# A change to a kernel

A Trainium2 kernel in Tile for eight cores. Each change is traced through the code before it is run; then its result is given, and at the end why.

## The inputs

From the reference program:

~~~python
D_MODEL = 1024
BATCH = 1
SEQ = 256
DEPTH = 1
RET_HEADS = 8
RET_DK = 64
RET_DV = 128
RET_CHUNK = 128
DIFF_HEADS = 8
DIFF_DK = 64
DIFF_DV = 2 * DIFF_DK
Q_BLOCK = 128
EPS = 1e-6
RET_QK = RET_HEADS * RET_DK
RET_V = RET_HEADS * RET_DV
DIFF_QK = DIFF_HEADS * 2 * DIFF_DK
DIFF_V = DIFF_HEADS * DIFF_DV
IN_SPLITS = (RET_QK, RET_QK, RET_V, RET_V, DIFF_QK, DIFF_QK, DIFF_V, DIFF_V, D_MODEL, D_MODEL)
N_IN = 2 * RET_QK + 2 * RET_V + 2 * DIFF_QK + 2 * DIFF_V + 2 * D_MODEL
DEPTH_2 = 2
N_A = DEPTH_2 // 2
N_B = DEPTH_2 - N_A
N_HEADS = 16
HEAD_DIM = D_MODEL // N_HEADS
D_FF = 2816
CONV_WIDTH = 31
RMS_EPS = 1e-6
LN_EPS = 1e-5
HALF_STEP = 0.5
_drawn_inputs = setup_float32
def setup_float32(seed=0):
    out = dict(first_inputs(seed))
    for name, value in second_inputs(seed + 1).items():
        if name != "x":
            out[name + "_2"] = value
    return out
def setup_float32(seed=0):
    import zlib
    import numpy as np
    out = dict(_drawn_inputs(seed))
    spreads = {}
    factors = {'ret_norm_g': 8.0,
     'diff_q_norm_g': 8.0,
     'diff_k_norm_g': 8.0,
     'diff_lq1': 200.0,
     'diff_lk1': 46.352,
     'diff_lq2': 8.0,
     'diff_lk2': 8.0,
     'diff_sub_norm_g': 8.0,
     'ffn1_norm_2': 5.305,
     'mix_norm_2': 4.666,
     'ffn2_norm_2': 6.256,
     'conv_b_pw1_2': 32.222,
     'conv_b_dw_2': 22.959,
     'conv_ln_g_2': 19.764,
     'conv_ln_b_2': 39.9,
     'conv_b_pw2_2': 28.198,
     'kv_norm_2': 18.5,
     'final_norm_2': 25.778}
    for name, (base, spread) in spreads.items():
        noise = np.random.default_rng([zlib.crc32(name.encode()), seed]).standard_normal(out[name].shape)
        drawn = base * np.exp(spread * noise) if base else spread * noise
        out[name] = __import__('jax').numpy.asarray(drawn.astype(out[name].dtype))
    for name, factor in factors.items():
        out[name] = (out[name] * factor).astype(out[name].dtype)
    return out
def setup_inputs():
    return {k: jnp.asarray(v).astype(jnp.bfloat16) for k, v in setup_float32(0).items()}
~~~

## The kernel

This version passes the check below. Parts that the changes do not touch are left out, as marked.

~~~python
import math
import ml_dtypes
import numpy as np
import concourse.bass as bass
from concourse import mybir
ALL = ("core_a", "core_b", "hbm")
BF = mybir.dt.bfloat16
F16 = mybir.dt.float16
F32 = mybir.dt.float32
OP = mybir.AluOpType
AF = mybir.ActivationFunctionType
AX = mybir.AxisListType
GROUPS = [list(range(8))]
def input_shard_spec():
    return {
# ... lines 16 to 26 left out
        "conv_w_dw_2": (None, None, ALL),
        "conv_b_dw_2": (None, ALL),
        "conv_ln_g_2": (None, ALL),
        "conv_ln_b_2": (None, ALL),
        "conv_w_pw2_2": (None, ALL, None),
        "attn_w_q_2": (None, None, ALL),
        "attn_w_o_2": (None, ALL, None),
    }
# ... lines 35 to 45 stand in the diff
        lg = math.log1p(-(2.0 ** (-5.0 - h)))
        d = (p[None, :] - p[:, None]).astype(np.float64)
        rtab[h, :, 0:128] = np.exp((d + 128) * lg) * 0.125
        rtab[h, :, 128:256] = np.where(d >= 0, np.exp(np.maximum(d, 0) * lg), 0.0) * 0.125
        slope = 2.0 ** (-(h + 1))
        e = (p[:, None] - p[None, :]).astype(np.float64)
# ... lines 52 to 61 stand in the diff
    V, S, T, G = nc.vector, nc.scalar, nc.tensor, nc.gpsimd
    consts_np, rtab_np, btab_np = _tables()
    d_const = nc.inline_tensor(consts_np, name="ktab_const")
    d_rtab = nc.inline_tensor(rtab_np, name="ktab_ret")
# ... lines 66 to 71 left out
    ):
        def W(shape, dt, name):
            return wp.tile(shape, dt, name=name)
        ov_next = [0, 0]
        def O(shape, dt, name, late=0):
            size = int(np.prod(shape[1:])) * mybir.dt.size(dt)
            off = ov_next[late]
            ov_next[late] = off + (size + 31) // 32 * 32
            return ov.tile(shape, dt, name=name, offset=off)
        def psA(shape, dt=F32):
            return pp.tile(shape, dt, name="psA", tag="A", bufs=3)
        def psB(shape, dt=F32):
            return pp.tile(shape, dt, name="psB", tag="B", bufs=3)
# ... lines 85 to 121 stand in the diff
                out=tile_ap,
                in_=src[:, bass.ds(pid * mul + off, n)].rearrange("(k p) c -> p k c", p=128),
            )
        w_qk_r = O([128, 8, 128], BF, "w_qk_r")
        w_qkd = O([128, 8, 256], BF, "w_qkd")
        w_v = O([128, 8, 256], BF, "w_v")
        w_gt = O([128, 8, 256], BF, "w_gt")
        w_mg = O([128, 8, 256], BF, "w_mg")
# ... lines 130 to 140 left out
        for t in range(2):
            nc.sync.dma_start(out=xo[16 * t:16 * t + 16, :], in_=ins["x"][0, bass.ds(pid * 16 + 128 * t, 16), :])
        wcols(w_gt[:, :, 0:128], w_in[0], 2048, 128)
        wcols(w_gt[:, :, 128:256], w_in[0], 6144, 128)
        wcols(w_mg[:, :, 0:128], w_in[0], 7168, 128)
        wcols(w_mg[:, :, 128:256], w_in[0], 8192, 128)
        w_ro = O([128, 8, 128], BF, "w_ro")
        w_do = O([128, 8, 128], BF, "w_do")
        nc.sync.dma_start(out=w_ro[:], in_=ins["ret_w_o"][0].rearrange("(k p) c -> p k c", p=128))
# ... lines 150 to 217 stand in the diff
            h = sp.tile(shape, F32, name="rsh" + tag)
            a = sp.tile(shape, F32, name="rsa" + tag)
            V.tensor_scalar(a[:].bitcast(I32), v.bitcast(I32), 1, None, op0=OP.logical_shift_right)
# ... lines 221 to 228 stand in the diff
        for t in range(2):
            V.scalar_tensor_tensor(junk[:], xt[:, t, :], 1.0, xt[:, t, :], op0=OP.mult, op1=OP.mult, accum_out=ss[:, t:t + 1])
        hi = O([128, 8, 256], F16, "hi")
        lo = O([128, 8, 256], F16, "lo")
        for c4 in range(2):
            xp = psA([128, 4, 256], BF)
            for c in range(4):
                for t in range(2):
# ... lines 237 to 244 stand in the diff
        V.tensor_copy(rtok[:], var1[:])
        rsqrt_(rtok[:], [128, 2], "x")
        epsv = W([128, 2], F32, "epsv")
        V.tensor_scalar(epsv[:], var1[:], 64e-6, None, op0=OP.mult)
        dg = W([128, 2, 128], F32, "dg")
        for t in range(2):
            V.tensor_scalar(dg[:, t, :], identb, rtok[:, t:t + 1], None, op0=OP.mult)
        ssb = psC([128, 256])
        T.matmul(ssb[:], lhsT=ones32[:], rhs=dg[:].rearrange("p t c -> p (t c)"), start=True, stop=True)
        rstd1 = W([128, 256], F32, "rstd1")
        V.tensor_copy(rstd1[:], ssb[:])
        xres = [W([128, 8, 16], F32, f"xres{t}") for t in range(2)]
        xop = psC([128, 8, 32], BF)
        for c in range(8):
# ... lines 259 to 267 stand in the diff
            for rhs in rhs_list:
                for c in range(8):
                    T.matmul(ps, lhsT=w[:, c, cols], rhs=rhs[:, c, :], start=(i == 0), stop=(i == n - 1))
                    i += 1
        full = slice(0, 128)
        qkh = W([128, 2, 256], F16, "qkh")
        qkl = W([128, 2, 256], F16, "qkl")
        zqk, rq = [], []
        for t in range(2):
# ... lines 277 to 285 left out
            V.tensor_reduce(rr[:], sq[:], axis=AX.X, op=OP.add)
            V.tensor_scalar(rr[:], rr[:], epsv[:, t:t + 1], None, op0=OP.add)
            rsqrt_(rr[:], [128, 4], "q")
            zn = sp.tile([128, 4, 64], F32, name="zn")
            V.tensor_tensor(zn[:], pz[:].rearrange("p (a b) -> p a b", b=64), rr[:].unsqueeze(2).to_broadcast([128, 4, 64]), op=OP.mult)
            pzt = psB([128, 2, 128])
# ... lines 292 to 298 stand in the diff
        proj(pr[:], w_qk_r, full, [hi])
        qr = W([64, 256], F16, "qr")
        kr = W([64, 256], F16, "kr")
        V.tensor_tensor(qr[:], pr[0:64, :], rstd1[0:64, :], op=OP.mult)
        V.tensor_tensor(kr[:], pr[64:128, :], rstd1[64:128, :], op=OP.mult)
        vv = W([128, 2, 256], F16, "vv")
        for t in range(2):
            pv = psA([128, 256])
            for c in range(8):
# ... lines 308 to 329 stand in the diff
            shared.append(t)
# ... lines 331 to 387 stand in the diff
                for m in range(3):
                    mw = 128 if m < 2 else 96
                    pg = psA([128, 2, 128])
# ... lines 391 to 401 stand in the diff
                pe = sp.tile([128, 2, 256], F16, name="pe")
                sums = sp.tile([128, 2], F32, name="sums")
                nm = sp.tile([128, 2], F32, name="nm")
                for j in range(2):
                    rows = slice(64 * j, 64 * j + 64)
                    s_ = psB([128, 256])
                    T.matmul(s_[:, 0:kw], lhsT=identb, rhs=btab[:, 256 - kw:256], start=True, stop=False)
# ... lines 409 to 420 left out
                pt = psC([128, 2, 128], F16)
# ... lines 422 to 429 left out
                po = psA([128, 2, 128])
                for b in range(t + 1):
                    T.matmul(po[:, 0, :], lhsT=vv[:, b, 0:128], rhs=sc[:, b, :], start=(b == 0), stop=(b == t))
                for b in range(t + 1):
                    T.matmul(po[:, 1, :], lhsT=vv[:, b, 128:256], rhs=aT[:, b, :], start=(b == 0), stop=(b == t))
                o2 = sp.tile([128, 2, 128], BF, name="o2")
                S.activation(o2[:], po[:], AF.Square)
                pn = psC([128, 2, 128])
                T.matmul(pn[:].rearrange("p a b -> p (a b)"), lhsT=onesb[:], rhs=o2[:].rearrange("p a b -> p (a b)"), start=True, stop=True)
# ... lines 439 to 445 stand in the diff
                    V.scalar_tensor_tensor(o16[:, j, :], po[:, j, :], gcol[:, j:j + 1], rn[:, j, :], op0=OP.mult, op1=OP.mult)
                xchg(ago[t], o16[:].rearrange("p a b -> p (a b)"), repeat="R p f -> S p R f")
            def block1b(t):
                q0 = 128 * t
                py = psA([128, 2, 128])
# ... lines 451 to 466 stand in the diff
            wf["ffn2", 1] = load_ffn("ffn2", 1)
            for t in range(2):
                ffn("ffn1", 0, 1, t, agb[0][t], [(R_MIX, agb[1][t])])
            glu = W([128, 286], F16, "glu")
            V.memset(glu[:, 0:30], 0.0)
            def conv(t):
                ag = agb[1][t]
                pg = psA([128, 2, 128])
# ... lines 475 to 484 stand in the diff
                    T.matmul(pc[:], lhsT=diag[:, j, :], rhs=glu[:, 128 * t + j:128 * t + j + 128], start=(j == 0), stop=(j == 30))
# ... lines 486 to 501 stand in the diff
                rsqrt_(ab2[:, 0:1], [128, 1], "l")
                V.scalar_tensor_tensor(ab2[:, 1:2], ms[:, 0:1], -1.0, ab2[:, 0:1], op0=OP.mult, op1=OP.mult)
                dl = sp.tile([128, 2, 128], F32, name="dl")
                for j in range(2):
                    V.tensor_scalar(dl[:, j, :], identb, ab2[:, j:j + 1], None, op0=OP.mult)
                pb = psC([128, 2, 128])
                T.matmul(pb[:].rearrange("p a b -> p (a b)"), lhsT=ones32[:], rhs=dl[:].rearrange("p a b -> p (a b)"), start=True, stop=True)
                dd = sp.tile([128, 128], F32, name="dd")
                V.tensor_tensor(dd[:], pb[:, 0, :], cs[:, 0, :], op=OP.mult)
                V.tensor_tensor(dd[:], pb[:, 1, :], dd[:], op=OP.add)
                ac = sp.tile([128, 128], F16, name="ac")
                S.activation(ac[:], dd[:], AF.Silu, bias=col(R_LNB), scale=col(R_LNG))
                reduce_stage(2, t, [(ac[:], w_p2)], 1.0, [(R_F2, agb[2][t])], bias=True)
            for t in range(2):
# ... lines 516 to 536 stand in the diff
            def attn(t):
                nb = t + 1
                ag = agb[4][t]
                pq_ = psA([128, 128])
# ... lines 541 to 589 stand in the diff
                        out=out[0, 128 * t:128 * t + 128, 128 * c:128 * c + 128].rearrange("(r s) p -> s r p", s=16),
                        in_=ot[16 * c:16 * c + 16, :, :],
                    )
~~~

## The check

Each version is built for the chip and then run in the instruction-level simulator with its race detector on. The run must end, and the outputs must be finite and agree with the reference within bounds. A version can fail by a data race, a semaphore race, a deadlock, NaN or inf, wrong values, a read of memory that it has not written, or a refusal by the build. The simulator fills memory that was never written with NaN and refuses most reads of bytes that still belong to an earlier tile. Tile gives a tile its slot at its first write; tiles of one tag take their slots in the order in which the code first writes them, while other ready work may be reordered; a deadlock over slots is found when the kernel is built.

## Change 1, to the kernel above

~~~diff
--- before.py
+++ after.py
@@ -35,11 +35,10 @@
 def _tables():
     p = np.arange(128)
     ident = np.eye(128)
-    upper = (p[:, None] > p[None, :]).astype(np.float64)
-    maskz = np.where(p[:, None] >= p[None, :], -1e30, 0.0)
+    rev = np.eye(128)[::-1]
+    maskr = np.where(127 - p[None, :] >= p[:, None], -1e30, 0.0)
     sel = (p[:, None] % 16 == np.arange(16)[None, :]).astype(np.float64)
-    blk = (p[:, None] // 64 == p[None, :] // 64).astype(np.float64)
-    consts = np.concatenate([ident, upper, maskz, blk, sel], 1).astype(ml_dtypes.bfloat16)
+    consts = np.concatenate([ident, rev, maskr, sel], 1).astype(ml_dtypes.bfloat16)
     rtab = np.zeros((8, 128, 256), np.float16)
     btab = np.zeros((8, 128, 256), ml_dtypes.bfloat16)
     for h in range(8):
@@ -52,10 +51,11 @@
         btab[h, :, 0:128] = (-slope * (e + 128)).astype(ml_dtypes.bfloat16)
         btab[h, :, 128:256] = np.where(e >= 0, -slope * e, -1e30).astype(ml_dtypes.bfloat16)
     return consts, rtab, btab
-R_NORM, R_F1, R_MIX, R_F2, R_KV, R_FIN, R_BP2 = 0, 8, 24, 40, 56, 64, 72
-R_RET, R_SUB, R_BA, R_BG, R_BDW, R_LNG, R_LNB, R_QG, R_KG, R_LQ, R_LK, R_DW = (
-    80, 81, 82, 83, 84, 85, 86, 87, 88, 89, 90, 91)
-NV = 122
+R_RET, R_SUB, R_QG, R_KG, R_LQ, R_LK = range(6)
+NE = 6
+R_DW, R_F1, R_MIX, R_F2, R_KV, R_FIN, R_BP2, R_BDW, R_LNG, R_LNB, R_BA, R_BG = (
+    0, 31, 47, 63, 79, 87, 95, 103, 104, 105, 106, 107)
+NV = 108
 def kernel(tc, ins, outs):
     nc = tc.nc
     out = outs[0]
@@ -85,37 +85,35 @@
         def psC(shape, dt=F32):
             return pp.tile(shape, dt, name="psC", tag="C", bufs=2)
         pid = nc.sync.partition_id()
+        cst = W([128, 400], BF, "cst")
+        nc.scalar.dma_start(out=cst[:], in_=d_const[:, :])
         xt = O([128, 2, 1024], BF, "xt")
         for t in range(2):
-            nc.sync.dma_start(out=xt[:, t, :], in_=ins["x"][0, 128 * t:128 * t + 128, :])
-        cst = W([128, 528], BF, "cst")
-        nc.sync.dma_start(out=cst[:], in_=d_const[:, :])
-        vec = W([128, 128], BF, "vec")
-        def vrow(r, n, src, eng=nc.scalar):
-            eng.dma_start(out=vec[r:r + n, :], in_=src)
-        V.memset(vec[:], 0.0)
-        vrow(R_NORM, 8, ins["norm_g"][0].rearrange("(k p) -> k p", p=128))
+            nc.scalar.dma_start(out=xt[:, t, :], in_=ins["x"][0, 128 * t:128 * t + 128, :])
+        vecn = W([8, 128], BF, "vecn")
+        nc.scalar.dma_start(out=vecn[:], in_=ins["norm_g"][0].rearrange("(k p) -> k p", p=128))
+        vece = W([NE, 128], BF, "vece")
+        vec = W([NV, 128], BF, "vec")
+        def vrow(tile_, r, n, src, eng=nc.gpsimd, cols=slice(0, 128)):
+            eng.dma_start(out=tile_[r:r + n, cols], in_=src)
         for off in (0, 64):
-            nc.scalar.dma_start(out=vec[R_QG:R_QG + 1, off:off + 64], in_=ins["diff_q_norm_g"][:, :])
-            nc.scalar.dma_start(out=vec[R_KG:R_KG + 1, off:off + 64], in_=ins["diff_k_norm_g"][:, :])
-        nc.scalar.dma_start(out=vec[R_LQ:R_LQ + 1, 0:64], in_=ins["diff_lq1"][:, :])
-        nc.scalar.dma_start(out=vec[R_LQ:R_LQ + 1, 64:128], in_=ins["diff_lq2"][:, :])
-        nc.scalar.dma_start(out=vec[R_LK:R_LK + 1, 0:64], in_=ins["diff_lk1"][:, :])
-        nc.scalar.dma_start(out=vec[R_LK:R_LK + 1, 64:128], in_=ins["diff_lk2"][:, :])
-        vrow(R_RET, 1, ins["ret_norm_g"][:, :])
-        vrow(R_SUB, 1, ins["diff_sub_norm_g"][:, :])
-        vrow(R_F1, 16, ins["ffn1_norm_2"][:, :].rearrange("l (k p) -> (l k) p", p=128))
-        vrow(R_MIX, 16, ins["mix_norm_2"][:, :].rearrange("l (k p) -> (l k) p", p=128))
-        vrow(R_F2, 16, ins["ffn2_norm_2"][:, :].rearrange("l (k p) -> (l k) p", p=128))
-        vrow(R_KV, 8, ins["kv_norm_2"][:].rearrange("(k p) -> k p", p=128))
-        vrow(R_FIN, 8, ins["final_norm_2"][:].rearrange("(k p) -> k p", p=128))
-        vrow(R_BP2, 8, ins["conv_b_pw2_2"][0].rearrange("(k p) -> k p", p=128))
-        vrow(R_BDW, 1, ins["conv_b_dw_2"][:, :])
-        vrow(R_LNG, 1, ins["conv_ln_g_2"][:, :])
-        vrow(R_LNB, 1, ins["conv_ln_b_2"][:, :])
-        vrow(R_DW, 31, ins["conv_w_dw_2"][0])
-        vrow(R_BA, 1, ins["conv_b_pw1_2"][:, bass.ds(pid * 128, 128)], nc.sync)
-        vrow(R_BG, 1, ins["conv_b_pw1_2"][:, bass.ds(pid * 128 + 1024, 128)], nc.sync)
+            c_ = slice(off, off + 64)
+            vrow(vece, R_QG, 1, ins["diff_q_norm_g"][:, :], cols=c_)
+            vrow(vece, R_KG, 1, ins["diff_k_norm_g"][:, :], cols=c_)
+            vrow(vece, R_LQ, 1, ins["diff_lq2" if off else "diff_lq1"][:, :], cols=c_)
+            vrow(vece, R_LK, 1, ins["diff_lk2" if off else "diff_lk1"][:, :], cols=c_)
+        vrow(vece, R_RET, 1, ins["ret_norm_g"][:, :])
+        vrow(vece, R_SUB, 1, ins["diff_sub_norm_g"][:, :])
+        vrow(vec, R_DW, 31, ins["conv_w_dw_2"][0])
+        vrow(vec, R_F1, 16, ins["ffn1_norm_2"][:, :].rearrange("l (k p) -> (l k) p", p=128))
+        vrow(vec, R_MIX, 16, ins["mix_norm_2"][:, :].rearrange("l (k p) -> (l k) p", p=128))
+        vrow(vec, R_F2, 16, ins["ffn2_norm_2"][:, :].rearrange("l (k p) -> (l k) p", p=128))
+        vrow(vec, R_KV, 8, ins["kv_norm_2"][:].rearrange("(k p) -> k p", p=128))
+        vrow(vec, R_FIN, 8, ins["final_norm_2"][:].rearrange("(k p) -> k p", p=128))
+        vrow(vec, R_BP2, 8, ins["conv_b_pw2_2"][0].rearrange("(k p) -> k p", p=128))
+        vrow(vec, R_BDW, 1, ins["conv_b_dw_2"][:, :])
+        vrow(vec, R_LNG, 1, ins["conv_ln_g_2"][:, :])
+        vrow(vec, R_LNB, 1, ins["conv_ln_b_2"][:, :])
         w_in = ins["w_in"]
         def wcols(tile_ap, src, off, n, mul=128):
             nc.sync.dma_start(
@@ -150,68 +148,81 @@
         nc.sync.dma_start(out=w_do[:], in_=ins["diff_w_o"][0].rearrange("(k p) c -> p k c", p=128))
         w_out = W([128, 1024], BF, "w_out")
         nc.sync.dma_start(out=w_out[:], in_=ins["w_out"][0])
-        def load_ffn(nm, i):
+        vrow(vec, R_BA, 1, ins["conv_b_pw1_2"][:, bass.ds(pid * 128, 128)], nc.sync)
+        vrow(vec, R_BG, 1, ins["conv_b_pw1_2"][:, bass.ds(pid * 128 + 1024, 128)], nc.sync)
+        pending = []
+        def later(dst, src):
+            pending.append((dst, src))
+        def release(after=None):
+            if pending:
+                dst, src = pending.pop(0)
+                ld = nc.sync.dma_start(out=dst, in_=src)
+                if after is not None:
+                    tc.add_manual_dep(
+                        ld.ins,
+                        after.ins.name,
+                        mybir.DependencyInfo(mybir.DependencyClass.Sync, mybir.DependencyReason.DATA),
+                        reason="load behind an exchange",
+                    )
+        def load_ffn(nm, i, n0=0):
             mk = (lambda *a: O(*a, late=1)) if i else W
             wg = mk([128, 8, 352], BF, f"wg_{nm}{i}")
             wu = mk([128, 8, 352], BF, f"wu_{nm}{i}")
             wd = mk([128, 3, 1024], BF, f"wd_{nm}{i}")
-            nc.sync.dma_start(out=wg[:], in_=ins[f"{nm}_w_gate_2"][i].rearrange("(k p) c -> p k c", p=128))
-            nc.sync.dma_start(out=wu[:], in_=ins[f"{nm}_w_up_2"][i].rearrange("(k p) c -> p k c", p=128))
-            nc.sync.dma_start(out=wd[:, 0:2, :], in_=ins[f"{nm}_w_down_2"][i, 0:256, :].rearrange("(k p) c -> p k c", p=128))
-            nc.sync.dma_start(out=wd[0:96, 2, :], in_=ins[f"{nm}_w_down_2"][i, 256:352, :])
+            for w_, src in ((wg, ins[f"{nm}_w_gate_2"]), (wu, ins[f"{nm}_w_up_2"])):
+                for k in range(2):
+                    later(w_[:, 4 * k:4 * k + 4, :], src[i, 512 * k:512 * k + 512, :].rearrange("(k p) c -> p k c", p=128))
+            later(wd[:, 0:2, :], ins[f"{nm}_w_down_2"][i, 0:256, :].rearrange("(k p) c -> p k c", p=128))
+            later(wd[0:96, 2, :], ins[f"{nm}_w_down_2"][i, 256:352, :])
+            for _ in range(n0):
+                release()
             return wg, wu, wd
         wf = {}
-        wf["ffn1", 0] = load_ffn("ffn1", 0)
+        wf["ffn1", 0] = load_ffn("ffn1", 0, 4)
+        def latercols(dst, src, off, n):
+            later(dst, src[:, bass.ds(pid * n + off, n)].rearrange("(k p) c -> p k c", p=128))
         w_pa = W([128, 8, 128], BF, "w_pa")
         w_pg = W([128, 8, 128], BF, "w_pg")
-        wcols(w_pa[:], ins["conv_w_pw1_2"][0], 0, 128)
-        wcols(w_pg[:], ins["conv_w_pw1_2"][0], 1024, 128)
+        latercols(w_pa[:], ins["conv_w_pw1_2"][0], 0, 128)
+        latercols(w_pg[:], ins["conv_w_pw1_2"][0], 1024, 128)
         w_p2 = W([128, 1024], BF, "w_p2")
-        nc.sync.dma_start(out=w_p2[:], in_=ins["conv_w_pw2_2"][0])
+        later(w_p2[:], ins["conv_w_pw2_2"][0])
         wf["ffn2", 0] = load_ffn("ffn2", 0)
         w_k = W([128, 8, 128], BF, "w_k")
         w_vv = W([128, 8, 128], BF, "w_vv")
-        wcols(w_k[:], ins["w_kv_2"], 0, 128)
-        wcols(w_vv[:], ins["w_kv_2"], 1024, 128)
+        latercols(w_k[:], ins["w_kv_2"], 0, 128)
+        latercols(w_vv[:], ins["w_kv_2"], 1024, 128)
         w_q = W([128, 8, 128], BF, "w_q")
-        nc.sync.dma_start(out=w_q[:], in_=ins["attn_w_q_2"][0].rearrange("(k p) c -> p k c", p=128))
+        later(w_q[:], ins["attn_w_q_2"][0].rearrange("(k p) c -> p k c", p=128))
         w_ao = W([128, 1024], BF, "w_ao")
-        nc.sync.dma_start(out=w_ao[:], in_=ins["attn_w_o_2"][0])
+        later(w_ao[:], ins["attn_w_o_2"][0])
         identb = cst[:, 0:128]
-        upper = cst[:, 128:256]
-        maskz = cst[:, 256:384]
-        sel = cst[:, 512:528]
+        rev = cst[:, 128:256]
+        maskr = cst[:, 256:384]
+        sel = cst[:, 384:400]
+        nc.scalar.preload_act_table_set("natural_log_exp_and_others")
         ident16 = W([128, 128], F16, "ident16")
+        rev16 = W([128, 128], F16, "rev16")
         ident32 = W([128, 128], F32, "ident32")
         V.tensor_copy(ident32[:], identb)
         V.tensor_copy(ident16[:], identb)
+        V.tensor_copy(rev16[:], rev)
         ones32 = W([128, 128], F32, "ones32")
         onesb = W([128, 128], BF, "onesb")
+        zeros = W([128, 256], F32, "zeros")
         V.memset(ones32[:], 1.0)
         V.memset(onesb[:], 1.0)
-        vps = psC([128, 128], BF)
-        T.transpose(vps[:, 0:NV], vec[0:NV, :], identb[0:NV, 0:NV])
+        V.memset(zeros[:], 0.0)
+        gn = W([128, 8], F32, "gn")
+        vc0 = W([128, NE], F32, "vc0")
         vc = W([128, NV], F32, "vc")
-        V.tensor_copy(vc[:], vps[:, 0:NV])
+        def vcol(dst, src, n):
+            vps = psC([128, 128], BF)
+            T.transpose(vps[:, 0:n], src[0:n, :], identb[0:n, 0:n])
+            V.tensor_copy(dst[:], vps[:, 0:n])
+        vcol(gn, vecn, 8)
         def col(r, n=1):
             return vc[:, r:r + n]
-        nc.scalar.preload_act_table_set("natural_log_exp_and_others")
-        lp = W([128, 4], F32, "lp")
-        V.memset(lp[:], 0.0)
-        V.tensor_mul(lp[0:64, 0:1], vc[0:64, R_LQ:R_LQ + 1], vc[0:64, R_LK:R_LK + 1])
-        V.tensor_mul(lp[64:128, 1:2], vc[64:128, R_LQ:R_LQ + 1], vc[64:128, R_LK:R_LK + 1])
-        lps = psC([128, 2])
-        T.matmul(lps[:], lhsT=ones32[:], rhs=lp[:, 0:2], start=True, stop=True)
-        S.activation(lp[:, 2:4], lps[:], AF.Exp)
-        lam = W([128, 1], F32, "lam")
-        V.scalar_tensor_tensor(lam[:], lp[:, 2:3], 0.2, lp[:, 3:4], op0=OP.add, op1=OP.subtract)
-        g32 = W([128, NV], F32, "g32")
-        V.tensor_scalar(g32[:], vc[:], 32.0, None, op0=OP.mult)
-        gcol = W([128, 8], F32, "gcol")
-        V.tensor_scalar(gcol[:, 0:1], col(R_RET), math.sqrt(128.0), None, op0=OP.mult)
-        V.tensor_scalar(gcol[:, 1:2], col(R_SUB), 0.8 * math.sqrt(128.0), None, op0=OP.mult)
-        V.tensor_scalar(gcol[:, 2:3], col(R_KG), 8.0, None, op0=OP.mult)
-        V.tensor_scalar(gcol[:, 3:4], col(R_BG), 0.5, None, op0=OP.mult)
         I32 = mybir.dt.int32
         def rsqrt_(v, shape, tag):
             y = sp.tile(shape, F32, name="rsy" + tag)
@@ -221,8 +232,11 @@
             V.tensor_scalar(y[:].bitcast(I32), a[:].bitcast(I32), -1.0, float(0x5F3759DF), op0=OP.mult, op1=OP.add)
             V.tensor_scalar(h[:], v, -0.5, None, op0=OP.mult)
             for it in range(2):
-                V.tensor_tensor(a[:], y[:], y[:], op=OP.mult)
-                V.tensor_tensor(a[:], a[:], h[:], op=OP.mult)
+                if shape[1] == 1:
+                    V.scalar_tensor_tensor(a[:], y[:], h[:], y[:], op0=OP.mult, op1=OP.mult)
+                else:
+                    V.tensor_tensor(a[:], y[:], y[:], op=OP.mult)
+                    V.tensor_tensor(a[:], a[:], h[:], op=OP.mult)
                 V.scalar_tensor_tensor(y[:] if it == 0 else v, a[:], 1.5, y[:], op0=OP.add, op1=OP.mult)
         ss = W([128, 2], F32, "ss")
         junk = W([128, 1024], BF, "junk")
@@ -237,8 +251,8 @@
                     T.transpose(xp[:, c, 128 * t:128 * t + 128], xt[:, t, 128 * (4 * c4 + c):128 * (4 * c4 + c) + 128], identb)
             for c in range(4):
                 k = 4 * c4 + c
-                S.activation(hi[:, k, :], xp[:, c, :], AF.Copy, scale=col(R_NORM + k))
-                V.scalar_tensor_tensor(lo[:, k, :], xp[:, c, :], col(R_NORM + k), hi[:, k, :], op0=OP.mult, op1=OP.subtract)
+                S.activation(hi[:, k, :], xp[:, c, :], AF.Copy, scale=gn[:, k:k + 1])
+                V.scalar_tensor_tensor(lo[:, k, :], xp[:, c, :], gn[:, k:k + 1], hi[:, k, :], op0=OP.mult, op1=OP.subtract)
         var1 = W([128, 2], F32, "var1")
         V.tensor_scalar(var1[:], ss[:], 1.0 / 1024, 1e-6, op0=OP.mult, op1=OP.add)
         rtok = W([128, 2], F32, "rtok")
@@ -259,9 +273,20 @@
             T.transpose(xop[:, c, :], xo[:, 128 * c:128 * c + 128], identb[0:32, 0:32])
         for t in range(2):
             V.tensor_copy(xres[t][:], xop[:, :, 16 * t:16 * t + 16])
-        diag = W([128, 31, 128], BF, "diag")
-        for j in range(31):
-            G.tensor_scalar(diag[:, j, :], identb, vc[:, R_DW + j:R_DW + j + 1], 0.5, op0=OP.mult, op1=OP.mult)
+        vcol(vc0, vece, NE)
+        lp = W([128, 4], F32, "lp")
+        V.memset(lp[:], 0.0)
+        V.tensor_mul(lp[0:64, 0:1], vc0[0:64, R_LQ:R_LQ + 1], vc0[0:64, R_LK:R_LK + 1])
+        V.tensor_mul(lp[64:128, 1:2], vc0[64:128, R_LQ:R_LQ + 1], vc0[64:128, R_LK:R_LK + 1])
+        lps = psC([128, 2])
+        T.matmul(lps[:], lhsT=ones32[:], rhs=lp[:, 0:2], start=True, stop=True)
+        S.activation(lp[:, 2:4], lps[:], AF.Exp)
+        lam = W([128, 1], F32, "lam")
+        V.scalar_tensor_tensor(lam[:], lp[:, 2:3], 0.2, lp[:, 3:4], op0=OP.add, op1=OP.subtract)
+        gcol = W([128, 8], F32, "gcol")
+        V.tensor_scalar(gcol[:, 0:1], vc0[:, R_RET:R_RET + 1], math.sqrt(128.0), None, op0=OP.mult)
+        V.tensor_scalar(gcol[:, 1:2], vc0[:, R_SUB:R_SUB + 1], 0.8 * math.sqrt(128.0), None, op0=OP.mult)
+        V.tensor_scalar(gcol[:, 2:3], vc0[:, R_KG:R_KG + 1], 8.0, None, op0=OP.mult)
         def proj(ps, w, cols, rhs_list):
             n = len(rhs_list) * 8
             i = 0
@@ -292,7 +317,7 @@
             for j in range(2):
                 T.transpose(pzt[:, j, :], zn[:, 2 * j:2 * j + 2, :].rearrange("p a b -> p (a b)"), ident32[:])
             cols = slice(128 * t, 128 * t + 128)
-            for j, g_ in enumerate((col(R_QG), gcol[:, 2:3])):
+            for j, g_ in enumerate((vc0[:, R_QG:R_QG + 1], gcol[:, 2:3])):
                 S.activation(qkh[:, j, cols], pzt[:, j, :], AF.Copy, scale=g_)
                 V.scalar_tensor_tensor(qkl[:, j, cols], pzt[:, j, :], g_, qkh[:, j, cols], op0=OP.mult, op1=OP.subtract)
         pr = psA([128, 256])
@@ -308,22 +333,27 @@
                 T.matmul(pv[:], lhsT=hi[:, c, 128 * t:128 * t + 128], rhs=w_v[:, c, :], start=(c == 0), stop=(c == 7))
             S.activation(vv[:, t, :], pv[:], AF.Copy, scale=rtok[:, t:t + 1])
         sg = W([128, 2, 256], F32, "sg")
-        mgz = W([128, 2, 256], F32, "mgz")
-        for j in range(2):
-            pg = psA([128, 256])
-            proj(pg[:], w_gt, slice(128 * j, 128 * j + 128), [hi])
-            gg = sp.tile([128, 256], F32, name="gg")
-            V.tensor_tensor(gg[:], pg[:], rstd1[:], op=OP.mult)
-            tg = sp.tile([128, 256], F32, name="tg")
-            V.tensor_scalar(tg[:], gg[:], -80.0, None, op0=OP.max)
-            S.activation(tg[:], tg[:], AF.Exp, scale=-1.0)
-            S.activation(tg[:], tg[:], AF.Ln, bias=1.0)
-            S.activation(tg[:], tg[:], AF.Exp, scale=-1.0)
-            V.tensor_tensor(sg[:, j, :], tg[:], gg[:], op=OP.mult)
-        for j in range(2):
-            pg = psA([128, 256])
-            proj(pg[:], w_mg, slice(128 * j, 128 * j + 128), [hi])
-            V.tensor_tensor(mgz[:, j, :], pg[:], rstd1[:], op=OP.mult)
+        mgs = W([128, 2, 256], F32, "mgs")
+        for w_, dst in ((w_gt, sg), (w_mg, mgs)):
+            for j in range(2):
+                pg = psA([128, 256])
+                proj(pg[:], w_, slice(128 * j, 128 * j + 128), [hi])
+                gg = sp.tile([128, 256], F32, name="gg")
+                V.tensor_tensor(gg[:], pg[:], rstd1[:], op=OP.mult)
+                tg = sp.tile([128, 256], F32, name="tg")
+                V.tensor_scalar(tg[:], gg[:], -80.0, None, op0=OP.max)
+                S.activation(tg[:], tg[:], AF.Exp, scale=-1.0)
+                S.activation(tg[:], tg[:], AF.Ln, bias=1.0)
+                if dst is sg:
+                    S.activation(tg[:], tg[:], AF.Exp, scale=-1.0)
+                    V.tensor_tensor(sg[:, j, :], tg[:], gg[:], op=OP.mult)
+                else:
+                    S.activation(mgs[:, j, :], tg[:], AF.Exp, scale=-1.0)
+        vcol(vc, vec, NV)
+        V.tensor_scalar(gcol[:, 3:4], col(R_BG), 0.5, None, op0=OP.mult)
+        diag = W([128, 31, 128], BF, "diag")
+        for j in range(31):
+            G.tensor_scalar(diag[:, j, :], identb, vc[:, R_DW + j:R_DW + j + 1], 0.5, op0=OP.mult, op1=OP.mult)
         shared = []
         def X(shape, dt, name):
             t = W(shape, dt, name)
@@ -331,57 +361,70 @@
             return t
         ago = [X([128, 8, 256], F16, f"ago{t}") for t in range(2)]
         NK = 7
-        rsb2 = [[X([128, 1024], F16, f"rsb{i}_{t}") for t in range(2)] for i in range(2)]
+        rsb2 = [[[X([128, 512], F16, f"rsb{i}_{t}_{h}") for h in range(2)] for t in range(2)] for i in range(2)]
         agb2 = [[X([128, 8, 128], F16, f"agb{i}_{t}") for t in range(2)] for i in range(2)]
+        rst2 = [[X([128, 8, 16], F32, f"rst{i}_{t}") for t in range(2)] for i in range(2)]
         rsb = [rsb2[i % 2] for i in range(NK)]
         agb = [agb2[i % 2] for i in range(NK)]
+        rst = [rst2[i % 2] for i in range(NK)]
         agk = [X([128, 8, 128], F16, f"agk{t}") for t in range(2)]
-        agf = [X([128, 8, 128], BF, f"agf{t}") for t in range(2)]
-        lnb = [X([8, 256], F32, f"lnb{t}") for t in range(2)]
-        nsem = 2 + 2 * NK + 2 * (NK - 1) + 2 + 2 + 2
+        lnb = [X([128, 8, 2], F32, f"lnb{t}") for t in range(2)]
+        nsem = 2 + 4 * 2 * NK + 2 + 2
         with tc.collective(replica_groups=GROUPS, shared_outs=[s[:] for s in shared], sems=nsem) as cc:
             sem_i = [0]
-            def xchg(dst, src, **pat):
+            def xchg(dst, src, loads=1, **pat):
                 s = cc.sems[sem_i[0]]
                 sem_i[0] += 1
                 inc = cc.remote_dma_broadcast_einops(dst[:], src, remote_sem=s, **pat)
+                trig = cc.last_trigger
                 cc.wait_inc(s, inc, acquire=[dst[:]])
-            def reduce_stage(i, t, lhs_list, scale, gains, last=False, bias=False):
-                part = sp.tile([128, 1024], F16, name="part")
+                for _ in range(loads):
+                    release(trig)
+            def reduce_stage(i, t, lhs_list, scale, gains, bias=False):
                 n = len(lhs_list)
+                pds = [psB([128, 512]) for _ in range(2)]
+                for j, (lh, rw) in enumerate(lhs_list):
+                    for hh in range(2):
+                        T.matmul(pds[hh][:], lhsT=lh, rhs=rw[:, 512 * hh:512 * hh + 512], start=(j == 0), stop=(j == n - 1))
                 for hh in range(2):
-                    pd = psB([128, 512])
-                    for j, (lh, rw) in enumerate(lhs_list):
-                        T.matmul(pd[:], lhsT=lh, rhs=rw[:, 512 * hh:512 * hh + 512], start=(j == 0), stop=(j == n - 1))
-                    if hh == 0:
-                        S.activation(part[:, 0:512], pd[:], AF.Copy)
-                    else:
-                        V.tensor_copy(part[:, 512:1024], pd[:])
-                rb = rsb[i][t]
-                xchg(rb, part[:], rearrange="R (S p) f -> S (R p) f")
+                    part = sp.tile([128, 512], F16, name=f"part{hh}")
+                    S.activation(part[:, 0:256], pds[hh][:, 0:256], AF.Copy)
+                    V.tensor_copy(part[:, 256:512], pds[hh][:, 256:512])
+                    xchg(rsb[i][t][hh], part[:], loads=hh, rearrange="R (S p) f -> S (R p) f")
                 if bias:
                     V.tensor_tensor(xres[t][:], xres[t][:], col(R_BP2, 8).unsqueeze(2).to_broadcast([128, 8, 16]), op=OP.add)
-                sm = psC([128, 8, 16])
+                sm = psC([128, 9, 16])
+                s2 = sp.tile([128, 8, 16], BF, name="s2")
+                xgs = [sp.tile([128, 8, 16], F16, name=f"xg{j}") for j in range(len(gains))]
+                def gained(j, hs):
+                    gr = gains[j][0]
+                    n_ = hs.stop - hs.start
+                    V.tensor_tensor(xgs[j][:, hs, :], xres[t][:, hs, :], vc[:, gr + hs.start:gr + hs.stop].unsqueeze(2).to_broadcast([128, n_, 16]), op=OP.mult)
+                for hh in range(2):
+                    hs = slice(4 * hh, 4 * hh + 4)
+                    rb = rsb[i][t][hh]
+                    for c in range(4):
+                        T.matmul(sm[:, 4 * hh + c, :], lhsT=rb[:, 128 * c:128 * c + 128], rhs=sel, start=True, stop=True)
+                    V.scalar_tensor_tensor(xres[t][:, hs, :], sm[:, hs, :], scale, xres[t][:, hs, :], op0=OP.mult, op1=OP.add)
+                    gained(0, hs)
+                    S.activation(s2[:, hs, :], xres[t][:, hs, :], AF.Square)
+                xchg(gains[0][1], xgs[0][:].rearrange("p a b -> p (a b)"), repeat="R p f -> S p R f")
                 for c in range(8):
-                    T.matmul(sm[:, c, :], lhsT=rb[:, 128 * c:128 * c + 128], rhs=sel, start=True, stop=True)
-                V.scalar_tensor_tensor(xres[t][:], sm[:], scale, xres[t][:], op0=OP.mult, op1=OP.add)
-                s2 = sp.tile([128, 8, 16], BF, name="s2")
-                S.activation(s2[:], xres[t][:], AF.Square)
-                st = psC([128, 16])
-                for c in range(8):
-                    T.matmul(st[:], lhsT=onesb[:], rhs=s2[:, c, :], start=(c == 0), stop=(c == 7))
+                    T.matmul(sm[:, 8, :], lhsT=onesb[:], rhs=s2[:, c, :], start=(c == 0), stop=(c == 7))
                 rv = sp.tile([128, 16], F32, name="rv")
-                V.tensor_scalar(rv[:], st[:], 1024e-6, None, op0=OP.add)
+                V.tensor_scalar(rv[:], sm[:, 8, :], 1.0 / 1024, 1e-6, op0=OP.mult, op1=OP.add)
                 rsqrt_(rv[:], [128, 16], "k")
-                for gr, dst in gains:
-                    xg = sp.tile([128, 8, 16], F32, name="xg")
-                    V.tensor_tensor(xg[:], xres[t][:], g32[:, gr:gr + 8].unsqueeze(2).to_broadcast([128, 8, 16]), op=OP.mult)
-                    xn = sp.tile([128, 8, 16], BF if last else F16, name="xnl" if last else "xn")
-                    V.tensor_tensor(xn[:], xg[:], rv[:].unsqueeze(1).to_broadcast([128, 8, 16]), op=OP.mult)
-                    xchg(dst, xn[:].rearrange("p a b -> p (a b)"), repeat="R p f -> S p R f")
+                xchg(rst[i][t], rv[:], repeat="R p f -> S p R f")
+                for j in range(1, len(gains)):
+                    gained(j, slice(0, 8))
+                    xchg(gains[j][1], xgs[j][:].rearrange("p a b -> p (a b)"), repeat="R p f -> S p R f")
             def chunk(ag, c):
                 return ag[:, :, 16 * c:16 * c + 16]
-            def ffn(nm, li, i, t, ag, gains, last=False):
+            def rstd(i, t):
+                return rst[i][t][:].rearrange("p a b -> p (a b)")
+            def rstd2(i, t, p=128):
+                return rst[i][t][0:p].rearrange("p a b -> p (a b)").unsqueeze(1).to_broadcast([p, 2, 128])
+            def ffn(nm, li, i, t, ag, gains):
                 wg, wu, wd = wf[nm, li]
                 hid = sp.tile([128, 3, 128], F16, name="hid")
                 lhs = []
@@ -391,11 +434,14 @@
                     for j, w in enumerate((wg, wu)):
                         for c in range(8):
                             T.matmul(pg[0:mw, j, :], lhsT=w[:, c, 128 * m:128 * m + mw], rhs=chunk(ag, c), start=(c == 0), stop=(c == 7))
+                    gu = sp.tile([128, 2, 128], F32, name="gu")
+                    V.tensor_tensor(gu[0:mw], pg[0:mw], rstd2(i - 1, t, mw), op=OP.mult)
                     sl = sp.tile([128, 128], F32, name="sl")
-                    S.activation(sl[0:mw, :], pg[0:mw, 0, :], AF.Silu)
-                    V.tensor_tensor(hid[0:mw, m, :], sl[0:mw, :], pg[0:mw, 1, :], op=OP.mult)
+                    S.activation(sl[0:mw, :], gu[0:mw, 0, :], AF.Silu)
+                    V.tensor_tensor(hid[0:mw, m, :], sl[0:mw, :], gu[0:mw, 1, :], op=OP.mult)
                     lhs.append((hid[0:mw, m, :], wd[0:mw, m, :]))
-                reduce_stage(i, t, lhs, 0.5, gains, last)
+                reduce_stage(i, t, lhs, 0.5, gains)
+            last_exp = []
             def block1(t):
                 kw = 128 * (t + 1)
                 q0 = 128 * t
@@ -439,7 +485,7 @@
                 rn = sp.tile([128, 2, 128], F32, name="rn")
                 V.tensor_scalar(rn[:], pn[:], 128e-6, None, op0=OP.add)
                 S.activation(rn[:], rn[:], AF.Ln)
-                S.activation(rn[:], rn[:], AF.Exp, scale=-0.5)
+                last_exp.append(S.activation(rn[:], rn[:], AF.Exp, scale=-0.5))
                 V.tensor_tensor(rn[:], rn[:], sg[:, :, q0:q0 + 128], op=OP.mult)
                 o16 = sp.tile([128, 2, 128], F16, name="o16")
                 for j in range(2):
@@ -451,16 +497,21 @@
                 for j, w in enumerate((w_ro, w_do)):
                     for c in range(8):
                         T.matmul(py[:, j, :], lhsT=w[:, c, :], rhs=ago[t][:, c, 128 * j:128 * j + 128], start=(c == 0), stop=(c == 7))
-                tm = sp.tile([128, 2, 128], F32, name="tm")
-                nc.scalar.preload_act_table_set("silu_and_others")
-                S.activation(tm[:], mgz[:, :, q0:q0 + 128], AF.Tanh, scale=0.5)
                 mm = sp.tile([128, 2, 128], F32, name="mm")
-                V.scalar_tensor_tensor(mm[:], tm[:], 1.0, py[:], op0=OP.add, op1=OP.mult)
+                V.tensor_tensor(mm[:], py[:], mgs[:, :, q0:q0 + 128], op=OP.mult)
                 m16 = sp.tile([128, 128], F16, name="m16")
                 V.tensor_tensor(m16[:], mm[:, 0, :], mm[:, 1, :], op=OP.add)
-                reduce_stage(0, t, [(m16[:], w_out)], 0.5, [(R_F1, agb[0][t])])
+                reduce_stage(0, t, [(m16[:], w_out)], 1.0, [(R_F1, agb[0][t])])
             for t in range(2):
                 block1(t)
+            ld = nc.scalar.preload_act_table_set("silu_and_others")
+            for e_ in last_exp:
+                tc.add_manual_dep(
+                    ld.ins,
+                    e_.ins.name,
+                    mybir.DependencyInfo(mybir.DependencyClass.Sync, mybir.DependencyReason.DATA),
+                    reason="table set after the last exp",
+                )
             for t in range(2):
                 block1b(t)
             wf["ffn1", 1] = load_ffn("ffn1", 1)
@@ -475,10 +526,12 @@
                 for j, w in enumerate((w_pa, w_pg)):
                     for c in range(8):
                         T.matmul(pg[:, j, :], lhsT=w[:, c, :], rhs=chunk(ag, c), start=(c == 0), stop=(c == 7))
+                gb = sp.tile([128, 2, 128], F32, name="gu")
+                V.tensor_tensor(gb[:], pg[:], rstd2(1, t), op=OP.mult)
                 th = sp.tile([128, 128], F32, name="th")
-                S.activation(th[:], pg[:, 1, :], AF.Tanh, bias=gcol[:, 3:4], scale=0.5)
+                S.activation(th[:], gb[:, 1, :], AF.Tanh, bias=gcol[:, 3:4], scale=0.5)
                 ab = sp.tile([128, 128], F32, name="ab")
-                V.tensor_scalar(ab[:], pg[:, 0, :], col(R_BA), None, op0=OP.add)
+                V.tensor_scalar(ab[:], gb[:, 0, :], col(R_BA), None, op0=OP.add)
                 V.scalar_tensor_tensor(glu[:, 30 + 128 * t:158 + 128 * t], th[:], 1.0, ab[:], op0=OP.add, op1=OP.mult)
                 pc = psA([128, 128])
                 for j in range(31):
@@ -486,16 +539,15 @@
                 cs = sp.tile([128, 2, 128], F32, name="cs")
                 V.tensor_scalar(cs[:, 0, :], pc[:], col(R_BDW), None, op0=OP.add)
                 S.activation(cs[:, 1, :], cs[:, 0, :], AF.Square)
-                pst = psC([1, 256])
-                T.matmul(pst[:], lhsT=ones32[:, 0:1], rhs=cs[:].rearrange("p a b -> p (a b)"), start=True, stop=True)
-                row = sp.tile([1, 256], F32, name="row")
+                pst = psC([128, 2])
+                for j in range(2):
+                    T.matmul(pst[:, j:j + 1], lhsT=cs[:, j, :], rhs=ones32[:, 0:1], start=True, stop=True)
+                row = sp.tile([128, 2], F32, name="row")
                 V.tensor_copy(row[:], pst[:])
-                xchg(lnb[t], row[:], repeat="R p f -> S (R p) f")
-                pl = psC([128, 2])
-                for j in range(2):
-                    T.matmul(pl[:, j:j + 1], lhsT=lnb[t][:, 128 * j:128 * j + 128], rhs=ones32[0:8, 0:1], start=True, stop=True)
+                xchg(lnb[t], row[:], repeat="R p f -> S p R f")
                 ms = sp.tile([128, 2], F32, name="ms")
-                V.tensor_scalar(ms[:], pl[:], 1.0 / 1024, None, op0=OP.mult)
+                V.tensor_reduce(ms[:], lnb[t][:].rearrange("p r j -> p j r"), axis=AX.X, op=OP.add)
+                V.tensor_scalar(ms[:], ms[:], 1.0 / 1024, None, op0=OP.mult)
                 ab2 = sp.tile([128, 2], F32, name="ab2")
                 V.tensor_tensor(ab2[:, 1:2], ms[:, 0:1], ms[:, 0:1], op=OP.mult)
                 V.scalar_tensor_tensor(ab2[:, 0:1], ms[:, 1:2], 1e-5, ab2[:, 1:2], op0=OP.add, op1=OP.subtract)
@@ -516,21 +568,26 @@
                 conv(t)
             for t in range(2):
                 ffn("ffn2", 0, 3, t, agb[2][t], [(R_F1 + 8, agb[3][t]), (R_KV, agk[t])])
-            k16 = W([128, 256], F16, "k16")
-            v16 = W([128, 2, 128], F16, "v16")
+            krev = W([128, 2, 128], F16, "krev")
+            vrev = W([128, 2, 128], F16, "vrev")
             def kvproj(t):
                 ag = agk[t]
                 pk = psA([128, 2, 128])
-                for c in range(8):
-                    T.matmul(pk[:, 0, :], lhsT=w_k[:, c, :], rhs=chunk(ag, c), start=(c == 0), stop=(c == 7))
-                for c in range(8):
-                    T.matmul(pk[:, 1, :], lhsT=w_vv[:, c, :], rhs=chunk(ag, c), start=(c == 0), stop=(c == 7))
-                V.tensor_copy(k16[:, 128 * t:128 * t + 128], pk[:, 0, :])
-                vt = sp.tile([128, 128], F16, name="vt")
-                S.activation(vt[:], pk[:, 1, :], AF.Copy)
-                pvt = psC([128, 128], F16)
-                T.transpose(pvt[:], vt[:], ident16[:])
-                V.tensor_copy(v16[:, t, :], pvt[:])
+                for j, w in enumerate((w_k, w_vv)):
+                    for c in range(8):
+                        T.matmul(pk[:, j, :], lhsT=w[:, c, :], rhs=chunk(ag, c), start=(c == 0), stop=(c == 7))
+                kv = sp.tile([128, 2, 128], F16, name="kv")
+                V.tensor_tensor(kv[:], pk[:], rstd2(3, t), op=OP.mult)
+                pt = psC([128, 2, 128], F16)
+                for j in range(2):
+                    T.transpose(pt[:, j, :], kv[:, j, :], ident16[:])
+                kvt = sp.tile([128, 2, 128], F16, name="kvt")
+                V.tensor_copy(kvt[:], pt[:])
+                pr = psC([128, 2, 128])
+                T.matmul(pr[:, 0, :], lhsT=kvt[:, 0, :], rhs=rev16[:], start=True, stop=True)
+                T.matmul(pr[:, 1, :], lhsT=rev16[:], rhs=kvt[:, 1, :], start=True, stop=True)
+                S.activation(krev[:, t, :], pr[:, 0, :], AF.Copy)
+                S.activation(vrev[:, t, :], pr[:, 1, :], AF.Copy)
             for t in range(2):
                 ffn("ffn1", 1, 4, t, agb[3][t], [(R_MIX + 8, agb[4][t])])
                 kvproj(t)
@@ -541,49 +598,54 @@
                 for c in range(8):
                     T.matmul(pq_[:], lhsT=w_q[:, c, :], rhs=chunk(ag, c), start=(c == 0), stop=(c == 7))
                 q16 = sp.tile([128, 128], F16, name="q16")
-                V.tensor_scalar(q16[:], pq_[:], 0.125, None, op0=OP.mult)
-                nc.scalar.preload_act_table_set("natural_log_exp_and_others")
+                V.scalar_tensor_tensor(q16[:], pq_[:], 0.125, rstd(4, t), op0=OP.mult, op1=OP.mult)
+                nk = 128 * nb
+                zs = [psB([128, nk]) for _ in range(2)]
+                for h in range(2):
+                    rows = slice(64 * h, 64 * h + 64)
+                    z = zs[h]
+                    for b in range(nb):
+                        T.matmul(z[:, 128 * b:128 * b + 128], lhsT=q16[rows, :], rhs=krev[rows, t - b, :], start=True, stop=(b > 0))
+                        if b == 0:
+                            T.matmul(z[:, 0:128], lhsT=identb, rhs=maskr, start=False, stop=True)
+                th = sp.tile([128, 2, 256], F32, name="zth")
+                cp = sp.tile([128, 2, 257], F32, name="zcp")
+                wt = sp.tile([128, 2, 256], F16, name="zwt")
+                V.memset(cp[:, :, 0:1], 1.0)
+                pw = psA([128, 2, 2, 128], F16)
+                wT = sp.tile([128, 2, 2, 128], F16, name="zwT")
+                for h in range(2):
+                    S.activation(th[:, h, 0:nk], zs[h][:], AF.Tanh, scale=0.5)
+                    V.tensor_scalar(th[:, h, 0:nk], th[:, h, 0:nk], -0.5, 0.5, op0=OP.mult, op1=OP.add)
+                    V.tensor_tensor_scan(cp[:, h, 1:nk + 1], th[:, h, 0:nk], zeros[:, 0:nk], 1.0, op0=OP.mult, op1=OP.add)
+                    V.tensor_tensor(wt[:, h, 0:nk], cp[:, h, 0:nk], cp[:, h, 1:nk + 1], op=OP.subtract)
+                    for b in range(nb):
+                        T.transpose(pw[:, h, b, :], wt[:, h, 128 * b:128 * b + 128], ident16[:])
+                    S.activation(wT[:, h, 0:nb, :], pw[:, h, 0:nb, :], AF.Copy)
                 po = psC([128, 128])
                 for h in range(2):
                     rows = slice(64 * h, 64 * h + 64)
-                    z = psB([128, 2, 128])
                     for b in range(nb):
-                        T.matmul(z[:, b, :], lhsT=k16[rows, 128 * b:128 * b + 128], rhs=q16[rows, :], start=True, stop=(b < t))
-                        if b == t:
-                            T.matmul(z[:, b, :], lhsT=identb, rhs=maskz, start=False, stop=True)
-                    zz = z[:, 0:nb, :]
-                    e = sp.tile([128, 2, 128], F32, name="e")
-                    S.activation(e[:, 0:nb, :], zz, AF.Abs)
-                    S.activation(e[:, 0:nb, :], e[:, 0:nb, :], AF.Exp, scale=-1.0)
-                    S.activation(e[:, 0:nb, :], e[:, 0:nb, :], AF.Ln, bias=1.0)
-                    lb = sp.tile([128, 2, 128], F32, name="lb")
-                    V.scalar_tensor_tensor(lb[:, 0:nb, :], zz, 0.0, e[:, 0:nb, :], op0=OP.min, op1=OP.subtract)
-                    lm = sp.tile([128, 2, 128], F16, name="lm")
-                    V.tensor_tensor(lm[:, 0:nb, :], lb[:, 0:nb, :], zz, op=OP.subtract)
-                    lr = psB([128, 2, 128])
-                    for b in range(nb):
-                        T.matmul(lr[:, b, :], lhsT=upper, rhs=lm[:, b, :], start=True, stop=(b == t))
-                        if b < t:
-                            T.matmul(lr[:, b, :], lhsT=onesb[:], rhs=lm[:, t, :], start=False, stop=True)
-                    V.tensor_tensor(lb[:, 0:nb, :], lr[:, 0:nb, :], lb[:, 0:nb, :], op=OP.add)
-                    wt = sp.tile([128, 2, 128], F16, name="wt")
-                    S.activation(wt[:, 0:nb, :], lb[:, 0:nb, :], AF.Exp)
-                    for b in range(nb):
-                        T.matmul(po[rows, :], lhsT=v16[:, b, rows], rhs=wt[:, b, :], start=(b == 0), stop=(b == t))
+                        T.matmul(po[rows, :], lhsT=vrev[:, t - b, rows], rhs=wT[:, h, b, :], start=(b == 0), stop=(b == t))
                 ao = sp.tile([128, 128], F16, name="ao")
                 V.tensor_copy(ao[:], po[:])
                 reduce_stage(5, t, [(ao[:], w_ao)], 1.0, [(R_F2 + 8, agb[5][t])])
             for t in range(2):
                 attn(t)
             for t in range(2):
-                ffn("ffn2", 1, 6, t, agb[5][t], [(R_FIN, agf[t])], last=True)
-            for t in range(2):
+                ffn("ffn2", 1, 6, t, agb[5][t], [(R_FIN, agb[6][t])])
+            for t in range(2):
+                rt = sp.tile([128, 8, 16], F32, name="rt")
+                V.tensor_tensor(rt[:], rst[6][t][:], sel.unsqueeze(1).to_broadcast([128, 8, 16]), op=OP.mult)
+                rf = sp.tile([128, 8], F32, name="rf")
+                V.tensor_reduce(rf[:], rt[:], axis=AX.X, op=OP.add)
                 ot = sp.tile([128, 8, 128], BF, name="ot")
-                pt = psA([128, 8, 128], BF)
+                pt = psA([128, 8, 128], F16)
                 for r in range(8):
-                    T.transpose(pt[:, r, :], agf[t][:, r, :], identb)
-                S.activation(ot[:, 0:4, :], pt[:, 0:4, :], AF.Copy)
-                V.tensor_copy(ot[:, 4:8, :], pt[:, 4:8, :])
+                    T.transpose(pt[:, r, :], agb[6][t][:, r, :], ident16[:])
+                for r in range(3):
+                    S.activation(ot[:, r, :], pt[:, r, :], AF.Copy, scale=rf[:, r:r + 1])
+                V.tensor_tensor(ot[:, 3:8, :], pt[:, 3:8, :], rf[:, 3:8].unsqueeze(2).to_broadcast([128, 5, 128]), op=OP.mult)
                 for c in range(8):
                     eng = nc.sync if c % 2 == 0 else nc.scalar
                     eng.dma_start(
~~~

### Trace

1. Hunks in order.
 - `_tables`: `cst` goes from 528 to 400 columns (ident, rev, maskr, sel).
 - Row constants are renumbered; `vec` splits into `vecn`, `vece`, `vec`; the memset of `vec` goes.
 - `pending`/`later`/`release` defer the weight loads.
 - `zeros`, `rev16`, `gn`, `vc0` are added and `vc` is written later.
 - `rsqrt_` gains a fused form for width 1.
 - `mgs` replaces `mgz`; `diag` moves.
 - `rsb` is split in halves, `rst` is added, `agf` goes, `lnb` becomes [128,8,2], `nsem` changes.
 - `reduce_stage` sends unnormalised `xg` and, separately, `rst`; consumers multiply by it.
 - `block1b` uses `mgs`; one preload is tied to `last_exp`.
 - LayerNorm statistics are laid out by token.
 - `kvproj` and `attn` use reversed keys and a scan.
 - The output stage scales by `rf`.

2. With the memset gone, is every transposed row written? `vec` rows: DW 0–30, F1 31–46, MIX 47–62, F2 63–78, KV 79–86, FIN 87–94, BP2 95–102, then BDW, LNG, LNB, BA, BG at 103–107. `NV = 108`, and each has a `vrow`; BA and BG come on `nc.sync` before `vcol(vc, vec, NV)`. `vece` rows 0–5: RET and SUB are 128 wide, the other four get both halves in the `off` loop. `vecn` has 8 rows. No hole.

3. Is any column read before its new source exists? `hi`/`lo` read `gn`, written by `vcol(gn, vecn, 8)`. `lam`, `gcol[:, 0:3]` and the q gain read `vc0`, written first. `diag`, `gcol[:, 3:4]`, `gained` and `col(...)` in conv follow `vcol(vc, ...)`. The transposes write 8, 6 and 108 two-byte columns, all even and unit step, the case in which the Trainium skill's PSUM page says each element lands at its own address.

4. Deferred loads: can a weight be read before code writes it? After `load_ffn("ffn1", 0, 4)` the list holds wd_a, wd_b, pa, pg, p2, six of ffn2-0, k, vv, q, ao: 15.
 - The two `ago` exchanges release 2, completing ffn1-0.
 - Stage 0 releases 3 per t (`loads=hh` gives 0 and 1, then gain and `rst`): pa, pg, p2 and three of ffn2-0, 8 in all.
 - Then 12 more are appended.
 - Stage 1 reaches 14 (rest of ffn2-0, k, vv, q).
 - Conv releases 4 per t, reaching 22: ao, all six of ffn1-1, one of ffn2-1.
 - Stage 3 releases up to 8 and the last 5 go.
 - Conv needs pa, pg, p2: present. Stage 3 needs ffn2-0: present. Stages 4, 5 and 6 are covered likewise.

5. Can the manual dependency close a cycle? `ld` waits for the trigger of an exchange already traced, whose inputs rest on earlier loads. Sync queue order follows the same direction. The late tiles overlay early weights, but their first writes come at conv or later, after the last reads in `block1b`.

6. Semaphore count: `ago` 2; seven stages × 2 × (2 halves + gain + `rst`) = 56; `lnb` 2; second gain to `agk` 2. The sum is 62, and `nsem = 2 + 56 + 2 + 2` is 62. Each exchange takes its own semaphore.

7. Can a peer overwrite `rst2[i % 2]`, `agb2` or a half of `rsb2` while it is read? `rst[i][t]` is sent after the sender holds stage i parts from all cores. A core's part i follows its part i-1, whose `gu` (in `attn`, `q16`) read `rst[i-2]`. The longest-lived reader is `kvproj(t)` on `rst[3]`, overwritten by `rst[5]`: part 5 goes through `krev[:, t, :]`, hence through that read. For `rsb`, part i needs `agb[i-1]` from the receiver, sent after it consumed `rsb[i-2]` through `xres`. Both chains order the reuse.

8. PSUM in `reduce_stage`: `sm` is 9·16·4 = 576 bytes. The eight chunk matmuls each start and stop. The sum into `sm[:, 8, :]` clears bits for the bank at c=0, but no group is open and data stay. Tags B (3 slots): `zs0`, `zs1`, `pds0`, then `pds1` takes the slot freed by the tanh of h=0. No cycle over slots.

9. Arithmetic of the norm: `mean + 1e-6`, `rsqrt`, gain unscaled, equals the old 32·g over sqrt(sum + 1024e-6). `chunk` orders tokens as 16r+s and `rst` flattens (a b) the same. The shift `i - 1` gives ffn stages 1, 3, 4, 6 the indices 0, 2, 3, 5; conv uses 1, `kvproj` 3, q 4. Could `xg` overflow F16 unnormalised? It needs |xres·g| above 65504; the base spread of the gains is not printed, so a small numeric risk remains.

10. Gate: sigmoid through exp/ln/exp with scale 1.0 equals (tanh+1)·0.5. LayerNorm: `pst[:, j]` gives [token, 1]; `lnb` summed over r gives the old `pl`. `rsqrt_` width 1: (y·h)·y, same value.

11. Attention. `krev` is Kᵀ·rev and `vrev` is rev·V. `maskr[q, j]` masks where key 127−j ≥ q, as `maskz` did. For b=0 the group is start, then mask with stop; b=1 is its own group. Masked: tanh = −1, th = −0.5·(−1)+0.5 = 1, weight 0. The scan from 1.0 gives the product of (1−σ) over nearer keys, and `cp[i] − cp[i+1]` is σ times it, the old exp of sums. `cp[:, :, 0:1]` is memset; for t=0 only 128 columns and one `pw` block are written and read. `vrev[:, t - b, rows]` matches the key blocks.

12. Table set: attn now needs only Tanh, already used under `silu_and_others`, so dropping the exp preload is consistent. `last_exp` does not cover the `mgs` exponentials; could they run after the load? They are traced much earlier, and the ScalarE page says a load is normally put before each activation that needs one. Little weight.

13. Output: `rt` selects s = p % 16 from `rst[6]`, giving `rf[p, r]` for token 16r+s, matching partition 16c+s of `pt`. `pt` is 8·128·2 = 2048 bytes, one bank. The ScalarE and VectorE reads share that bank, and Tile serialises them.

14. Space: −4096 (`agf`), −1920 (`lnb`), −488 (`g32`), +2048 (`rst`), +1024 (`zeros`), with a few KiB added in `sp`. The total cannot be formed from the printed lines.

15. Weighing: no certain fault appears. The riskiest new access is the remote overwrite of `rst[3]` by `rst[5]`, closed by part 5 depending on `krev`. Residual risks are SBUF space, F16 range and the unseen `cc.last_trigger`. The forecast is a pass.

Verdict before the run: it passes the check (chance of passing: 77 in 100).

### Result

The version passed the check.

## Why change 1 passed

A near version failed with a data race:

~~~text
concourse.bass_interp.WorkerRaceCondition: Worker process crashed during simulation: 1 (exit code 1), 3 (exit code 1), 4 (exit code 1), 5 (exit code 1), 7 (exit code 1), 8 (exit code 1)
[cut]
~~~

From that version to this one:

~~~diff
--- before.py
+++ after.py
@@ -601,19 +601,20 @@
                 V.scalar_tensor_tensor(q16[:], pq_[:], 0.125, rstd(4, t), op0=OP.mult, op1=OP.mult)
                 nk = 128 * nb
-                z = psB([128, 2, nk])
+                zs = [psB([128, nk]) for _ in range(2)]
                 for h in range(2):
                     rows = slice(64 * h, 64 * h + 64)
+                    z = zs[h]
                     for b in range(nb):
-                        T.matmul(z[:, h, 128 * b:128 * b + 128], lhsT=q16[rows, :], rhs=krev[rows, t - b, :], start=True, stop=(b > 0))
+                        T.matmul(z[:, 128 * b:128 * b + 128], lhsT=q16[rows, :], rhs=krev[rows, t - b, :], start=True, stop=(b > 0))
                         if b == 0:
-                            T.matmul(z[:, h, 0:128], lhsT=identb, rhs=maskr, start=False, stop=True)
+                            T.matmul(z[:, 0:128], lhsT=identb, rhs=maskr, start=False, stop=True)
                 th = sp.tile([128, 2, 256], F32, name="zth")
                 cp = sp.tile([128, 2, 257], F32, name="zcp")
                 wt = sp.tile([128, 2, 256], F16, name="zwt")
                 V.memset(cp[:, :, 0:1], 1.0)
-                S.activation(th[:, :, 0:nk], z[:], AF.Tanh, scale=0.5)
                 pw = psA([128, 2, 2, 128], F16)
                 wT = sp.tile([128, 2, 2, 128], F16, name="zwT")
                 for h in range(2):
+                    S.activation(th[:, h, 0:nk], zs[h][:], AF.Tanh, scale=0.5)
                     V.tensor_scalar(th[:, h, 0:nk], th[:, h, 0:nk], -0.5, 0.5, op0=OP.mult, op1=OP.add)
                     V.tensor_tensor_scan(cp[:, h, 1:nk + 1], th[:, h, 0:nk], zeros[:, 0:nk], 1.0, op0=OP.mult, op1=OP.add)
~~~

The easiest place to break was the score matmuls of `attn`. `lhsT=q16[rows, :]` with `rows = slice(64 * h, 64 * h + 64)` puts head 0 on array rows 0–63 and head 1 on rows 64–127, two row tiles.

The deciding rule is the Trainium skill's PSUM page: different row tiles may not access one PSUM bank at the same time, and software must keep them apart.

The near version wrote both heads into `z = psB([128, 2, nk])`: 1024 bytes per partition at t=0, 2048 at t=1, one bank either way. Tile gives two TensorE instructions only queue order, which does not cover row tiles.

At t=1, head 0's b=1 matmul is followed directly by head 1's b=0 matmul. That is one such pair; the printed part of the message reports `WorkerRaceCondition` and names no instruction. At t=0 the heads' matmuls are two row tiles in one bank too, with the full-height `lhsT=identb` mask between them.

`zs = [psB([128, nk]) for _ in range(2)]` gives each head its own tile, and two live tiles never share a bank. The kernel before the change likewise took `z = psB([128, 2, 128])` inside the head loop. `po[rows, :]` may stay shared: its operands span all 128 rows, and the heads differ in column tile and partitions.

On a chip. No chip run of this version is shown, and a pass in the simulator leaves that open.

The trace in hindsight. The forecast was right. Step 11 came nearest but examined only groups and masking of `z`; steps 8 and 11 did not ask whether the two heads' row tiles share a bank, the risk the near version met. Step 15 named the `rst[3]` overwrite as riskiest instead; its chain through `krev` does hold. The recount agrees: 15 pending loads, then 8, 14, 22 and 27 released; 62 semaphores; 576 bytes for `sm`. Step 5 rested partly on the `ov` pool and early tiles in left-out lines, step 14 on a total that cannot be formed, step 12 on load placement. The pass settles, for these inputs and this checker, F16 range, SBUF space and `cc.last_trigger`.

To carry over. When matmuls contract over partition slices starting at 0 and 64, check that each slice's output has its own PSUM tile, because TensorE queue order does not keep different row tiles apart in one bank.
